# A change to a kernel

A Trainium2 kernel in raw Bass. Each change is traced through the code before it is run; then its result is given, and at the end why.

## The inputs

From the reference program:

~~~python
D_MODEL = 1024
BATCH = 1
SEQ = 1024
DEPTH = 2
DEC_BATCH = 8
DEC_SEQ = 16
PAST_LEN = 512
CHUNK = 64
N_MIXERS = 2
N_HGRN_LAYERS = (DEPTH + 1) // 2
N_GLA_LAYERS = DEPTH // 2
HGRN_EXPAND = 128
HGRN_HEADS = D_MODEL // HGRN_EXPAND
HGRN_DK = HGRN_EXPAND
HGRN_DV = D_MODEL // HGRN_HEADS
HGRN_FDIM = HGRN_HEADS * HGRN_DK
GLA_HEADS = 4
GLA_KEY_DIM = D_MODEL // 2
GLA_VAL_DIM = D_MODEL
GLA_DK = GLA_KEY_DIM // GLA_HEADS
GLA_DV = GLA_VAL_DIM // GLA_HEADS
GLA_GATE_RANK = 16
GLA_GATE_NORMALIZER = 16.0
D_FF = 2816
CONV_WIDTH = 3
ALPHA = (2.0 * DEPTH) ** 0.25
BETA = (8.0 * DEPTH) ** -0.25
LN_EPS = 1e-5
RMS_EPS = 1e-6
kernel_name = "hgrn2_gla_convffn_streaming_step"
~~~

The reference program's inputs, by name, type and shape:

~~~text
x_prompt: float32 [1, 1024, 1024]
x_sample: float32 [8, 16, 1024]
state_hgrn: float32 [1, 8, 8, 128, 128]
state_gla: float32 [1, 8, 4, 128, 256]
state_ffn_conv: float32 [2, 8, 2, 2816]
lb_param: float32 [3, 1024]
hgrn_w_in: float32 [1, 1024, 4096]
hgrn_w_out: float32 [1, 1024, 1024]
hgrn_norm_g: float32 [1, 128]
gla_w_in: float32 [1, 1024, 3088]
gla_w_gk2: float32 [1, 16, 512]
gla_b_gk2: float32 [1, 512]
gla_w_out: float32 [1, 1024, 1024]
gla_norm_g: float32 [1, 256]
ln_mix_g: float32 [2, 1024]
ln_mix_b: float32 [2, 1024]
ffn_w_up: float32 [2, 1024, 5632]
ffn_conv_w: float32 [2, 3, 2816]
ffn_conv_b: float32 [2, 2816]
ffn_w_down: float32 [2, 2816, 1024]
ln_ffn_g: float32 [2, 1024]
ln_ffn_b: float32 [2, 1024]
~~~

## The kernel

This version passes the check below. Parts that the changes do not touch are left out, as marked.

~~~python
import concourse.bass as bass
from concourse import mybir
from contextlib import ExitStack
P = 128
D = 1024
KD = D // P
PROMPT, STREAMS, STREAM_T = 1024, 8, 16
T = PROMPT + STREAMS * STREAM_T
NT = T // P
PT = PROMPT // P
CH = 384
NC = T // CH
TPC = CH // P
# ... lines 14 to 19 stand in the diff
ALPHA = 4.0 ** 0.25
LN_EPS, RMS_EPS = 1e-5, 1e-6
LEVELS = [64, 32, 16, 8, 4, 2, 1]
NL = len(LEVELS)
DEC_FROM = LEVELS.index(STREAM_T // 2)
UNIT = 1024
ROWS = 2 * STREAMS + 4
TAILS = 2 + 2 * STREAMS
# ... lines 28 to 30 left out
U_H = 0
U_WH = U_H + 4 * HEADS_H
U_F0 = U_WH + 8
U_R = U_F0 + 6 * GROUPS
U_G = U_R + 1
U_WG = U_G + 6 * HEADS_G
U_F1 = U_WG + 8
class Signal:
    def __init__(self, sem, per, base=0):
        self.sem, self.per, self.base = sem, per, base
    def at(self, i, k):
        return i * self.per + (self.base + k)
    def layer(self, n, passes):
        return Signal(self.sem, self.per, n * self.per * passes)
def build(nc, A, out):
# ... lines 46 to 48 left out
    with ExitStack() as ctx:
# ... lines 50 to 66 left out
        eps_rms = place("eps_rms", [P, 1], F32)
# ... lines 68 to 71 left out
        xt_hi = place("xt_hi", [P, KD, T], F32R)
        xt_lo = place("xt_lo", [P, KD, T], F32R)
        tm = place("tm", [P, NT, D], F32)
        ring_hi, ring_lo, ring_raw = [], [], []
# ... lines 76 to 81 left out
        att = {}
# ... lines 83 to 120 left out
        rt = tm[0:RANK, :, D - P:D]
# ... lines 122 to 139 left out
        bank = [ctx.enter_context(nc.psum_tensor(f"bank{i}", [P, 512], F32)) for i in range(8)]
        x2_dram = nc.dram_tensor("x2_scratch", (T, D), F32, kind="Internal").ap()
        def sem(name):
            return ctx.enter_context(nc.semaphore(name))
        const_in = sem("const_in")
        x_in = [sem(f"x_in{t}") for t in range(NT)]
        slot_in = [sem(f"slot_in{s}") for s in range(6)]
# ... lines 147 to 155 left out
        ln_std = sem("ln_std")
# ... lines 157 to 163 stand in the diff
        lnrow_in = sem("lnrow_in")
        prep = sem("prep")
# ... lines 166 to 181 stand in the diff
                        g=("z_proj", "z_abs", "z_min", "z_exp", "z_log", "scan_in", "k_ready"))
# ... lines 183 to 186 left out
        SIG = {"h": {k: Signal(sem(f"att_{k}"), v) for k, v in attention_signals("h", DV_H).items()}, "g": {}}
# ... lines 188 to 190 left out
        def ffn_signals():
            s = dict(a_pe=3, a_out=3, conv=3, gelu=1, b_pe=3, mult=3, h_hi=1, h_lo=1, prev=1, tail=2)
            sig = {k: Signal(sem(f"f_{k}"), v) for k, v in s.items()}
            sig["down"] = Signal(sem("f_down"), 2 * NT)
# ... lines 195 to 202 stand in the diff
        tails_dma = sem("tails_dma")
        def blocks(tile, m, n_tokens):
# ... lines 205 to 223 stand in the diff
        WR = 3 * D
# ... lines 225 to 253 left out
        def _(sp):
# ... lines 255 to 258 left out
            for r in range(3):
                sp.dma_start(att["h"]["lb"][:, :, r], A["lb_param"][r].rearrange("(h p) -> p h", p=P)).then_inc(const_in, 16)
            for t in range(NT):
                src = A["x_prompt"][0, t * P:(t + 1) * P, :] if t < PT else A["x_sample"].rearrange("b s d -> (b s) d")
# ... lines 263 to 275 stand in the diff
                        sp.wait_ge(S["vg_pe"].sem, S["vg_pe"].at(i - 1, S["vg_pe"].per))
                    for part, col in ((0, K["vc"]), (1, K["gc"])):
# ... lines 278 to 282 left out
                        sp.wait_ge(S["z_proj"].sem, S["z_proj"].at(i - 1, 3))
                    sp.dma_start(tile["wgk"][:, :], A["gla_w_gk2"][0][:, bass.ds(i * P, P)]).then_inc(S["wgk_in"].sem, 16)
# ... lines 285 to 294 left out
                sp.wait_ge(S["s0new"].sem, S["s0new"].at(i, STREAMS))
                sp.dma_start(K["stream_out"][:, bass.ds(i, 1), :, :].rearrange("b o k v -> k (b o) v"),
                             tile["s0"][:, :, :]).then_inc(S["stream_out"].sem, 16)
            def out_unit(w, u):
                half, kp = u // 4, u % 4
                sp.dma_start(ring_raw[u % 6][:, :].rearrange("p (k n) -> p k n", k=2),
# ... lines 301 to 307 stand in the diff
                    out_unit(w, u)
# ... lines 309 to 321 left out
            def up_units(layer, j, waits):
                F = {k: v.layer(layer, NFF) for k, v in FSIG.items()}
                for u in range(2):
                    for part, done in ((0, "a_pe"), (1, "b_pe")):
                        if waits:
                            sp.wait_ge(F[done].sem, (j * 2 + (u - 2)) * 3 + (F[done].base + 3))
                        sp.dma_start(ring_raw[2 * u + part][:, :].rearrange("p (k n) -> p k n", k=KD),
                                     A["ffn_w_up"][layer][:, bass.ds(j * (2 * P) + (part * FF + u * P), P)]
# ... lines 330 to 336 stand in the diff
                                 ).then_inc(slot_in[4 + u], 16)
            def lnrows(layer, kind, dst):
                for j, name in enumerate((f"ln_{kind}_g", f"ln_{kind}_b")):
# ... lines 340 to 368 left out
            sp.wait_ge(SIG["h"]["stream_out"].sem, SIG["h"]["stream_out"].at(HEADS_H, 0))
            ffn(0)
# ... lines 371 to 377 stand in the diff
                sp.dma_start(x2_dram[t * P:(t + 1) * P, :], tm[:, t, :]).then_inc(x2_out, 16)
            sp.dma_start(att["g"]["norm"][:, :], A["gla_norm_g"][0].partition_broadcast(P)).then_inc(const_in, 16)
# ... lines 380 to 401 left out
        def _(pool):
# ... lines 403 to 430 left out
            with pool.Fori(0, HEADS_H) as i:
                head_units(KIND["h"], i)
# ... lines 433 to 439 stand in the diff
            pool.memset(att["g"]["qz"][:, :, :], 0.0).then_inc(start_pool, 1)
            with pool.Fori(0, HEADS_G) as i:
# ... lines 442 to 445 left out
        def _(pe):
            def mm3(dst, w_hi, w_lo, x_hi, x_lo, start, stop):
                nc.tensor.matmul(dst, w_hi, x_hi, start=start, stop=False)
                nc.tensor.matmul(dst, w_hi, x_lo, start=False, stop=False)
                return nc.tensor.matmul(dst, w_lo, x_hi, start=False, stop=stop)
            def project_feature_major(slot, b0, done, width=P, before=None):
                for c in range(NC):
                    if before:
                        before(c)
                    for k in range(KD):
                        last = mm3(bank[b0 + c][0:width, 0:CH],
                                   ring_hi[slot][:, k * width:(k + 1) * width], ring_lo[slot][:, k * width:(k + 1) * width],
                                   xt_hi[:, k, c * CH:(c + 1) * CH], xt_lo[:, k, c * CH:(c + 1) * CH],
                                   k == 0, k == KD - 1)
                    last.then_inc(done, 1)
            def transpose_tile(t, job):
                for hf in range(2):
                    if job + hf >= 2:
                        pe.wait_ge(tj_lo, job + hf - 1)
                    for k in range(4):
                        kk = 4 * hf + k
# ... lines 467 to 476 stand in the diff
                    pe.wait_ge(unit_split, U + 1)
                    if not first:
# ... lines 479 to 489 stand in the diff
                        for x, t in enumerate(tiles):
                            last = nc.tensor.transpose(bank[b][:, x * P:(x + 1) * P], tile["c0"][:, t * P:(t + 1) * P], ident[:, :])
                        last.then_inc(S["kt_pe"].sem, 1)
                    for t in range(NT):
                        last = nc.tensor.matmul(bank[7][:, t:t + 1], tile["c1"][:, t * P:(t + 1) * P], ones[:, :],
                                                start=True, stop=True)
# ... lines 496 to 503 left out
                        last.then_inc(S["kvp_pe"].sem, 1)
# ... lines 505 to 509 left out
                        last = nc.tensor.matmul(bank[7][:, 0:dv], tile["qz"][:, s, :], tile["s0"][:, s, :],
                                                start=False, stop=(s == STREAMS - 1))
                    last.then_inc(S["odec_pe"].sem, 1)
                    wait("vz", p, 1)
                    for jb, b in zip(range(npj), (3, 4) if n == "h" else (5, 6, 3, 4)):
                        if n == "g":
                            wait("chain", p, (jb + 1) * per_job)
                        last = nc.tensor.matmul(bank[b][:, :], tile["kt"][:, PT, :],
# ... lines 518 to 536 stand in the diff
                    wait("qh", p, 1)
                    wait("o_add", p, 1)
                    if n == "g":
                        wait("s0new", p, STREAMS)
                    for jb in range(npj):
                        if jb >= 2:
                            wait("o_add", p, 1 + (jb - 1) * per_job)
                        for x in range(per_job):
# ... lines 545 to 547 left out
                            if c > 0:
                                last = nc.tensor.matmul(dst, tile["qh"][:, c * P:(c + 1) * P], tile["chain"][:, c - 1, :],
                                                        start=False, stop=True)
# ... lines 551 to 586 stand in the diff
                pe.wait_ge(S["final"].sem, S["final"].at(heads, 0))
# ... lines 588 to 607 left out
                for t in (NT - 2, NT - 1):
                    pe.wait_ge(ln_done, 2 * layer * NT + t + 1)
# ... lines 610 to 622 stand in the diff
                        pe.wait_ge(unit_split, unit + (2 * u + 1))
# ... lines 624 to 631 left out
                        pe.wait_ge(F["mult"].sem, F["mult"].at(f, 0))
# ... lines 633 to 666 left out
                pe.wait_ge(F["mult"].sem, F["mult"].at(NFF - 1, 3))
# ... lines 668 to 698 left out
        def _(act):
            def activate(*a, **k):
                return nc.scalar.activation(*a, **k)
# ... lines 702 to 706 left out
            def ln_rstd(t, n):
                act.wait_ge(ln_moments, n + 1)
                activate(log_var[:, t:t + 1], moments[:, t, 1:2], ACT.Ln, bias=eps_ln[:, :]).then_inc(ln_log, 1)
# ... lines 710 to 718 stand in the diff
                    return slice(c * CH, (c + 1) * CH)
                def token_keys():
                    p = i - 1
                    for jb, (b, t0, t1) in enumerate(((6, 0, 4), (3, 4, 8), (4, 8, 9))):
# ... lines 723 to 772 stand in the diff
                            activate(tile["c0"][:, cols(c)], bank[c][:, 0:CH], ACT.Abs, bias=tile["bcol"][:, :]
                                     ).then_inc(S["z_abs"].sem, 1)
                        wait("z_abs", i, 3)
# ... lines 776 to 825 stand in the diff
                job = job0 + 2 * NT
                for t in range(NT + 2):
                    if t < NT:
                        ln_rstd(t, 2 * layer * NT + t)
                    if t >= 2:
                        act.wait_ge(w_done, (2 * layer + 1) * NT + t - 1)
# ... lines 832 to 838 stand in the diff
                    f = j * 2 + u
                    for c in range(NC):
# ... lines 841 to 899 left out
        def _(dve):
            V = nc.vector
# ... lines 902 to 921 left out
            def attention(K, i, first, last_):
                n, dv = K["n"], K["dv"]
                S, tile = SIG[n], att[n]
                def wait(name, it, k):
                    dve.wait_ge(S[name].sem, S[name].at(it, k))
                def cols(c):
# ... lines 928 to 942 stand in the diff
                        V.tensor_scalar(tile["c1"][:, :], tile["c1"][:, :], tile["span"][:, bass.ds(i, 1), 0],
                                        tile["floor"][:, bass.ds(i, 1), 0], ALU.mult, ALU.add).then_inc(S["forget"].sem, 1)
# ... lines 945 to 947 left out
                        src = tile["c0"]
# ... lines 949 to 951 left out
                            V.tensor_scalar(tile["c1"][:, cols(c)], bank[c][:, 0:CH], tile["bcol"][:, :], 0.0,
                                            ALU.add, ALU.min).then_inc(S["z_min"].sem, 1)
                        wait("z_min", i, 3)
                        wait("z_log", i, 1)
                        V.tensor_tensor(tile["c1"][:, :], tile["c1"][:, :], tile["c0"][:, :], ALU.subtract
                                        ).then_inc(S["scan_in"].sem, 1)
                        wait("scan_in", i, 1)
                        src = tile["c1"]
                    V.tensor_tensor_scan(tile["b"][:, :], keep[:, :], src[:, :], 0.0, ALU.mult, ALU.add).then_inc(S["scanned"].sem, 1)
                    wait("scanned", i, 1)
                    def sub(x):
# ... lines 963 to 977 stand in the diff
                                        ALU.mult).then_inc(S["lvl"].sem, 1)
# ... lines 979 to 1003 stand in the diff
                    decay(x)
                wait("lvl_pe", i, NL - 1)
                wait("pred", i, preds_after(NL - 3))
                V.tensor_tensor(tile["c1"][:, :], tile["q"][:, :], tile["k"][:, :], ALU.mult).then_inc(S["prod"].sem, 1)
                place_scores(NL - 2)
                wait("lvl_pe", i, NL)
# ... lines 1010 to 1021 stand in the diff
                V.tensor_copy(tile["dec"][:, PT:PT + STREAMS],
                              tile["e"][:, PROMPT:T].rearrange("p (s n) -> p s n", n=STREAM_T)[:, :, STREAM_T - 1]
                              ).then_inc(S["dec"].sem, 1)
                wait("qh", i, 1)
                for s in range(STREAMS):
                    last = V.tensor_copy(tile["qz"][:, s, s * STREAM_T:(s + 1) * STREAM_T],
                                         tile["qh"][:, PROMPT + s * STREAM_T:PROMPT + (s + 1) * STREAM_T])
                last.then_inc(S["qz"].sem, 1)
                wait("kh_exp", i, 1)
                V.tensor_tensor(tile["c0"][:, :], tile["c0"][:, :], tile["k"][:, :], ALU.mult).then_inc(S["kh"].sem, 1)
# ... lines 1032 to 1035 left out
                def wait(name, it, k):
                    dve.wait_ge(S[name].sem, S[name].at(it, k))
# ... lines 1038 to 1055 left out
                                       ALU.mult, ALU.add).then_inc(S["o_add"].sem, 1)
# ... lines 1057 to 1062 left out
                                           ALU.mult, ALU.add).then_inc(S["s0new"].sem, 1)
            def add_diagonal(K, p):
# ... lines 1065 to 1067 left out
                for c in range(PT):
                    jb, x = c // per_job, c % per_job
                    if x == 0:
# ... lines 1071 to 1093 stand in the diff
                job = job0 + 2 * NT
                dve.wait_ge(lnrow_in, 32 * (2 * layer + 1))
                for half in range(2):
                    for t in range(NT + (2 if half else 0)):
# ... lines 1098 to 1109 left out
                        if half == 1 and t >= 2:
# ... lines 1111 to 1123 stand in the diff
                dve.wait_ge(params_rd, layer + 1)
# ... lines 1125 to 1154 left out
                        V.tensor_tensor(x, x, bank[3 + c][:, 0:CH], ALU.mult).then_inc(F["mult"].sem, 1)
# ... lines 1156 to 1164 left out
                def group(j, g, down):
# ... lines 1166 to 1172 left out
                    if down:
                        for t in range(NT):
                            if t == 0:
                                dve.wait_ge(AD.sem, AD.at(j - 1, 0))
# ... lines 1177 to 1183 stand in the diff
                    group(j + 1, 0, True)
                dve.wait_ge(AD.sem, AD.at(GROUPS - 1, 0))
# ... lines 1186 to 1246 left out
    level = _np.zeros((P, NL * 64), _np.float32)
# ... lines 1248 to 1270 left out
~~~

## The check

Each version is built for the chip and then run in the instruction-level simulator with its race detector on. The run must end, and the outputs must be finite and agree with the reference within bounds. A version can fail by a data race, a semaphore race, a deadlock, NaN or inf, wrong values, a read of memory that it has not written, or a refusal by the build. The simulator fills memory that was never written with NaN and refuses most reads of bytes that still belong to an earlier tile. The race detector takes semaphore waits and drains, with what follows from them, as order. Queue order serves between TensorE's matmuls and transposes, except in the row-tile case below; on another engine it does not order a compute instruction's write after an earlier compute instruction's read, whatever the distance. It also counts as data races, when nothing orders them, two engines on one PSUM bank and 32-partition quadrant, reads included; two matmuls from different row tiles of one tiling mode into one bank and quadrant; and two Pool instructions in which different Q7 cores both read or both write the same 16 partitions, the cores being counted from each operand's start partition. A wait on an engine's compute instruction covers its earlier compute instructions. Most reads of SBUF or PSUM bytes last written under another tensor's name are refused, padding included.

## Change 1, to the kernel above

~~~diff
--- before.py
+++ after.py
@@ -14,6 +14,7 @@
 FF = 2816
 NFF = FF // P
 GROUPS = NFF // 2
+DOWN_ALL = GROUPS * 2 * NT + 1
 HEADS_H, HEADS_G = 8, 4
 DV_H, DV_G = 128, 256
 RANK = 16
@@ -157,7 +158,6 @@
         ln_step = sem("ln_step")
         ln_a = sem("ln_apply")
         ln_done = sem("ln_done")
-        scaled = sem("scaled")
         res_in = [sem(f"res_in{t}") for t in range(NT)]
         x2_out = sem("x2_out")
         y_out = sem("y_out")
@@ -166,16 +166,14 @@
         start_dve = sem("start_dve")
         start_pool = sem("start_pool")
         def attention_signals(n, dv):
-            tpj = 512 // (2 * dv)
-            nvg = -(-NT // tpj)
             npj = PT * dv // 512
             s = dict(
                 q_proj=3, k_proj=3, z_proj=3, q_sig=3, k_sig=3, q_ready=3, k_ready=1, g_act=1,
                 log_f=1, z_abs=3, z_min=3, z_exp=1, z_log=1, scan_in=1, scanned=1,
-                sub=NL, exp=NL, lvl=NL, lvl_pe=NL, pred=NL + 4, e=1, dec=1, prod=1, qh=1, qz=1, kh_sub=2, kh_exp=1,
+                sub=NL, exp=NL, lvl=NL, lvl_pe=NL, pred=2 * NL + NL - DEC_FROM, e=1, dec=1, prod=1, qh=1, qz=1, kh_sub=2, kh_exp=1,
                 kh=1, kt_pe=3, kt=3, dots_pe=1, dots=1, vz=1, kvp_pe=npj, chain=PT, odec_pe=1,
-                kvd_pe=npj, s0new=STREAMS, o_pe=npj, o_add=NT, squares=NT, lss=1, rstd=1, final=NT,
-                gated=2 if n == "h" else 1, vg_pe=nvg, vg=nvg, forget=2,
+                kvd_pe=npj, s0new=STREAMS, o_pe=npj, o_add=NT, squares=NT, lss=1, rstd=1, gated_o=1, final=1,
+                gated=2 if n == "h" else 1, vg_pe=NT, vg=NT, forget=2,
             )
             s.update(s0_in=16, state_out=16, stream_out=16)
             only = dict(h=("q_sig", "k_sig", "log_f", "forget"),
@@ -195,8 +193,10 @@
             sig["added"] = Signal(sem("f_added"), 2 * NT)
             return sig
         FSIG = ffn_signals()
+        def ffn_sums(layer):
+            return (Signal(FSIG["down"].sem, 2 * NT, layer * DOWN_ALL + 1),
+                    Signal(FSIG["added"].sem, 2 * NT, layer * (DOWN_ALL - 1 + NT) + NT))
         rows_sem = sem("rows_in")
-        params_pe = sem("params_pe")
         params_rd = sem("params_ready")
         tails_pe = sem("tails_pe")
         tails_cp = sem("tails_copied")
@@ -205,19 +205,25 @@
             return tile[:, 0:n_tokens].rearrange("p (g w) -> p g w", w=2 * m)
         def level_tokens(level):
             return T if level >= DEC_FROM else PROMPT
-        def merged(n_vg):
-            order = []
-            for j in range(n_vg):
-                order.append(("vg", j))
-                order += [("level", x) for x in range(j * NL // n_vg, (j + 1) * NL // n_vg)]
-            return order
+        MERGED = [("level", 0), ("vg", 0), ("vg", 1)]
+        for x in range(1, NL):
+            MERGED += [("level", x), ("vg", x + 1)]
+        MERGED += [("vg", t) for t in range(NL + 1, NT)]
+        def vg_dst(dv, t):
+            slots = 2 * 512 // (2 * dv)
+            c = (t % slots) * 2 * dv
+            return bank[6 + c // 512][:, c % 512:c % 512 + 2 * dv]
+        def scores(x, t):
+            if t == PT:
+                return bank[4 + x % 2][:, 0:P]
+            return bank[2 * (x % 2) + t // 4][:, (t % 4) * P:(t % 4 + 1) * P]
         def preds_after(x):
-            return x + 1 + max(0, x - DEC_FROM + 1)
+            return 2 * (x + 1) + max(0, x - DEC_FROM + 1)
         KIND = {
-            "h": dict(n="h", heads=HEADS_H, dv=DV_H, tpj=2, unit0=U_H, units=4, scale=1.0, w=A["hgrn_w_in"][0],
+            "h": dict(n="h", heads=HEADS_H, dv=DV_H, first="k", second="q", unit0=U_H, units=4, scale=1.0, w=A["hgrn_w_in"][0],
                       qc=0, kc=D, vc=2 * D, gc=3 * D, state_in=A["state_hgrn"][0], state_out=out["hgrn_p"][0, 0],
                       stream_out=out["hgrn_s"][0]),
-            "g": dict(n="g", heads=HEADS_G, dv=DV_G, tpj=1, unit0=U_G, units=6, scale=1.0 / 16.0, w=A["gla_w_in"][0],
+            "g": dict(n="g", heads=HEADS_G, dv=DV_G, first="q", second="k", unit0=U_G, units=6, scale=1.0 / 16.0, w=A["gla_w_in"][0],
                       qc=0, kc=D // 2, vc=D, gc=2 * D, state_in=A["state_gla"][0], state_out=out["gla_p"][0, 0],
                       stream_out=out["gla_s"][0]),
         }
@@ -263,13 +269,14 @@
                 sp.dma_start(tm[:, t, :], src).then_inc(x_in[t], 16)
             def attention(K, i, first):
                 S, w, dv, tile = SIG[K["n"]], K["w"], K["dv"], att[K["n"]]
-                for s, col, done, cnt in ((0, K["qc"], "q_proj", 3), (1, K["kc"], "k_proj", 3)):
+                for s, x, cnt in ((0, K["first"], 3), (1, K["second"], 3)):
+                    src = w[:, bass.ds(i * P + K[x + "c"], P)].rearrange("(k p) n -> p k n", p=P)
+                    done = x + "_proj"
                     if not first:
                         sp.wait_ge(S[done].sem, S[done].at(i - 1, cnt))
                     elif K["n"] == "g" and s == 0:
                         sp.wait_ge(S["r_pe"].sem, 3)
-                    sp.dma_start(ring_raw[s][:, :].rearrange("p (k n) -> p k n", k=KD),
-                                 w[:, bass.ds(i * P + col, P)].rearrange("(k p) n -> p k n", p=P)).then_inc(slot_in[s], 16)
+                    sp.dma_start(ring_raw[s][:, :].rearrange("p (k n) -> p k n", k=KD), src).then_inc(slot_in[s], 16)
                 kk = UNIT // (2 * dv)
                 for u in range(KD // kk):
                     if not first and u == 0:
@@ -301,7 +308,8 @@
                              w[kp * 2 * P:(kp + 1) * 2 * P, half * 512:(half + 1) * 512].rearrange("(k p) n -> p k n", p=P)
                              ).then_inc(slot_in[u % 6], 16)
             def out_units_first(S, w, heads):
-                for u, (done, cnt) in enumerate((("q_proj", 3), ("k_proj", 3), ("vg_pe", S["vg_pe"].per))):
+                first, second = ("k_proj", "q_proj") if S is SIG["h"] else ("q_proj", "k_proj")
+                for u, (done, cnt) in enumerate(((first, 3), (second, 3), ("vg_pe", NT))):
                     sp.wait_ge(S[done].sem, S[done].at(heads - 1, cnt))
                     out_unit(w, u)
                 for u in range(3, 6):
@@ -330,7 +338,7 @@
                                      .rearrange("(k p) n -> p k n", p=P)).then_inc(slot_in[2 * u + part], 16)
             def down_units(layer, j, waits):
                 if waits:
-                    dn = FSIG["down"].layer(layer, GROUPS)
+                    dn = ffn_sums(layer)[0]
                     sp.wait_ge(dn.sem, dn.at(j - 1, 2 * NT))
                 for u in range(2):
                     sp.dma_start(ring_raw[4 + u][:, :], A["ffn_w_down"][layer][bass.ds(j * (2 * P) + u * P, P), :]
@@ -371,7 +379,7 @@
             sp.wait_ge(FSIG["a_pe"].sem, NFF * 3)
             sp.dma_start(ring_raw[0][:, 0:KD * RANK].rearrange("p (k n) -> p k n", k=KD),
                          A["gla_w_in"][0][:, WR:WR + RANK].rearrange("(k p) n -> p k n", p=P)).then_inc(slot_in[0], 16)
-            sp.wait_ge(FSIG["down"].sem, GROUPS * 2 * NT)
+            sp.wait_ge(FSIG["down"].sem, DOWN_ALL)
             sp.wait_ge(ln_done, 2 * NT)
             sp.wait_ge(tails_dma, 32)
             for t in range(NT):
@@ -433,7 +441,7 @@
             out_units(slot_base["wh"], U_WH)
             ffn_units(slot_base["f0"], U_F0)
             split(U_R, 0, 16 * (slot_base["r"][0] + 1), KD * RANK)
-            pool.wait_ge(FSIG["down"].sem, GROUPS * 2 * NT)
+            pool.wait_ge(FSIG["down"].sem, DOWN_ALL)
             pool.wait_ge(ln_done, 2 * NT)
             pool.wait_ge(tails_dma, 32)
             pool.memset(att["g"]["a"][:, :, :], 0.0)
@@ -467,10 +475,10 @@
                         last = nc.tensor.transpose(bank[4 + hf][:, k * P:(k + 1) * P], tm[:, t, kk * P:(kk + 1) * P], ident[:, :])
                     last.then_inc(tj_done, 1)
             def attention(K, i, first, last_):
-                n, dv, tpj = K["n"], K["dv"], K["tpj"]
+                n, dv = K["n"], K["dv"]
                 S, tile = SIG[n], att[n]
                 U = i * K["units"] + K["unit0"]
-                nvg, npj = S["vg_pe"].per, S["kvp_pe"].per
+                npj = S["kvp_pe"].per
                 def wait(name, it, k):
                     pe.wait_ge(S[name].sem, S[name].at(it, k))
                 if not last_:
@@ -479,11 +487,11 @@
                         wait("pred", i - 1, S["pred"].per)
                     def chunk_ready(c):
                         pe.wait_ge(tj_lo, 2 * TPC * (c + 1))
-                    project_feature_major(0, 0, S["q_proj"].sem, before=(chunk_ready if first and n == "h" else None))
+                    project_feature_major(0, 0, S[K["first"] + "_proj"].sem, before=(chunk_ready if first and n == "h" else None))
                 if not first:
                     p = i - 1
                     wait("kh", p, 1)
-                    wait("vg", p, nvg)
+                    wait("vg", p, NT)
                     if last_:
                         wait("pred", p, S["pred"].per)
                     for jb, (b, tiles) in enumerate(((6, range(0, 4)), (3, range(4, 8)), (4, range(8, 9)))):
@@ -518,19 +526,19 @@
                                                 tile["vz"][:, :, :].rearrange("p s v -> p (s v)")[:, jb * 512:(jb + 1) * 512],
                                                 start=True, stop=True)
                         last.then_inc(S["kvd_pe"].sem, 1)
+                if n == "g" and not last_:
+                    pe.wait_ge(S["wgk_in"].sem, S["wgk_in"].at(i, 16))
+                    pe.wait_ge(S["rt"].sem, 3)
+                    for c in range(NC):
+                        wait("q_ready", i, c + 1)
+                        nc.tensor.matmul(bank[c][:, 0:CH].rearrange("p (t n) -> p t n", n=P), tile["wgk"][:, :],
+                                         rt[:, c * TPC:(c + 1) * TPC, :], start=True, stop=True).then_inc(S["z_proj"].sem, 1)
                 if not last_:
                     pe.wait_ge(unit_split, U + 2)
                     if not first:
                         wait("s0new", i - 1, STREAMS)
                         wait("chain", i - 1, PT)
-                    project_feature_major(1, 3, S["k_proj"].sem)
-                    if n == "g":
-                        pe.wait_ge(S["wgk_in"].sem, S["wgk_in"].at(i, 16))
-                        pe.wait_ge(S["rt"].sem, 3)
-                        for c in range(NC):
-                            wait("q_ready", i, c + 1)
-                            nc.tensor.matmul(bank[c][:, 0:CH].rearrange("p (t n) -> p t n", n=P), tile["wgk"][:, :],
-                                             rt[:, c * TPC:(c + 1) * TPC, :], start=True, stop=True).then_inc(S["z_proj"].sem, 1)
+                    project_feature_major(1, 3, S[K["second"] + "_proj"].sem)
                 if not first:
                     p = i - 1
                     wait("chain", p, PT)
@@ -551,36 +559,33 @@
                         last.then_inc(S["o_pe"].sem, 1)
                 if not last_:
                     kk = UNIT // (2 * dv)
-                    for what, x in merged(nvg):
+                    slots = 512 // dv
+                    for what, x in MERGED:
                         if what == "vg":
                             if x == 0:
                                 pe.wait_ge(unit_split, U + K["units"])
-                                if not first:
-                                    wait("o_add", i - 1, NT)
-                            if x >= 2:
-                                wait("vg", i, x - 1)
-                            for y, t in enumerate(range(x * tpj, min(NT, (x + 1) * tpj))):
-                                dst = bank[6 + x % 2][:, y * 2 * dv:(y + 1) * 2 * dv]
-                                for k in range(KD):
-                                    s, c = 2 + k // kk, (k % kk) * 2 * dv
-                                    xh, xl = xt_hi[:, k, t * P:(t + 1) * P], xt_lo[:, k, t * P:(t + 1) * P]
-                                    last = mm3(dst, xh, xl, ring_hi[s][:, c:c + 2 * dv], ring_lo[s][:, c:c + 2 * dv],
-                                               k == 0, k == KD - 1)
+                            if x < slots and x % (slots // 2) == 0 and not first:
+                                wait("o_add", i - 1, NT - PT // 2 if x == 0 and n == "h" else NT)
+                            if x >= slots:
+                                wait("vg", i, x - slots + 1)
+                            dst = vg_dst(dv, x)
+                            for k in range(KD):
+                                s, c = 2 + k // kk, (k % kk) * 2 * dv
+                                xh, xl = xt_hi[:, k, x * P:(x + 1) * P], xt_lo[:, k, x * P:(x + 1) * P]
+                                last = mm3(dst, xh, xl, ring_hi[s][:, c:c + 2 * dv], ring_lo[s][:, c:c + 2 * dv],
+                                           k == 0, k == KD - 1)
                             last.then_inc(S["vg_pe"].sem, 1)
                         else:
-                            m, c = LEVELS[x], tile["c0"] if x % 2 == 0 else tile["c1"]
+                            c = tile["c0"] if x % 2 == 0 else tile["c1"]
                             if x == 0:
                                 wait("k_sig" if n == "h" else "k_ready", i, 3 if n == "h" else 1)
                                 wait("q_ready" if n == "h" else "z_min", i, 3)
                             wait("lvl", i, x + 1)
-                            if x >= 3:
-                                wait("pred", i, preds_after(x - 3))
+                            if x >= 2:
+                                wait("pred", i, preds_after(x - 2))
                             for t in range(PT + (1 if x >= DEC_FROM else 0)):
                                 ct = c[:, t * P:(t + 1) * P]
-                                dst = bank[x % 3][:, t * 64:(t + 1) * 64] if t < PT else bank[3 + x % 3][:, 0:64]
-                                last = nc.tensor.matmul(dst.rearrange("p (g w) -> p g w", w=m), ct,
-                                                        ct.rearrange("p (g w) -> p g w", w=2 * m)[:, :, m:2 * m],
-                                                        start=True, stop=True)
+                                last = nc.tensor.matmul(scores(x, t), ct, ct, start=True, stop=True)
                             last.then_inc(S["lvl_pe"].sem, 1)
             def out_projection(layer, unit0, job0):
                 S, heads = (SIG["h"], HEADS_H) if layer == 0 else (SIG["g"], HEADS_G)
@@ -610,13 +615,13 @@
                     transpose_tile(t, job + 2 * t)
             def ffn(layer, unit0, job0, job_next):
                 F = {k: v.layer(layer, NFF) for k, v in FSIG.items()}
-                DN, AD = FSIG["down"].layer(layer, GROUPS), FSIG["added"].layer(layer, GROUPS)
+                DN, AD = ffn_sums(layer)
                 pe.wait_ge(rows_sem, 48 * (layer + 1))
                 pe.wait_ge(w_added, (2 * layer + 2) * NT)
                 for f in range(NFF):
                     last = nc.tensor.transpose(bank[3][:, f * ROWS:(f + 1) * ROWS], rows_in[:, f * P:(f + 1) * P],
                                                ident[0:ROWS, 0:ROWS])
-                last.then_inc(params_pe, 1)
+                last.then_inc(DN.sem, 1)
                 def up(j, unit, first=False):
                     for u in range(2):
                         f = j * 2 + u
@@ -710,9 +715,8 @@
                 act.wait_ge(ln_log, n + 1)
                 activate(inv_std[:, t:t + 1], log_var[:, t:t + 1], ACT.Exp, scale=-0.5).then_inc(ln_std, 1)
             def attention(K, i, first, last_):
-                n, dv, tpj = K["n"], K["dv"], K["tpj"]
+                n, dv = K["n"], K["dv"]
                 S, tile = SIG[n], att[n]
-                nvg = S["vg_pe"].per
                 def wait(name, it, k):
                     act.wait_ge(S[name].sem, S[name].at(it, k))
                 def cols(c):
@@ -723,50 +727,70 @@
                         wait("kt_pe", p, jb + 1)
                         activate(tile["kt"][:, t0:t1, :], bank[b][:, 0:(t1 - t0) * P].rearrange("p (t n) -> p t n", n=P),
                                  ACT.Copy).then_inc(S["kt"].sem, 1)
+                def level(x):
+                    m, c = LEVELS[x], tile["c0"] if x % 2 == 0 else tile["c1"]
+                    v = blocks(c, m, level_tokens(x))
+                    wait("sub", i, x + 1)
+                    activate(v[:, :, 0:m], v[:, :, 0:m], ACT.Exp, scale=-K["scale"])
+                    activate(v[:, :, m:2 * m], v[:, :, m:2 * m], ACT.Exp, scale=K["scale"]).then_inc(S["exp"].sem, 1)
+                def squares():
+                    p = i - 1
+                    for x, t in enumerate([PT] + list(range(PT))):
+                        wait("o_add", p, x + 1)
+                        if x > 0:
+                            wait("squares", p, x)
+                        activate(tile["junk"][:, :], tile["v"][:, t, :], ACT.Square, accum_out=tile["ss"][:, t:t + 1]
+                                 ).then_inc(S["squares"].sem, 1)
+                def rms():
+                    p = i - 1
+                    wait("squares", p, NT)
+                    activate(tile["lss"][:, :], tile["ss"][:, :], ACT.Ln, scale=1.0 / dv, bias=eps_rms[:, :]).then_inc(S["lss"].sem, 1)
+                    wait("lss", p, 1)
+                    activate(tile["rstd"][:, :], tile["lss"][:, :], ACT.Exp, scale=-0.5).then_inc(S["rstd"].sem, 1)
+                def take_vg(t):
+                    wait("vg_pe", i, t + 1)
+                    if t == 0 and not first:
+                        wait("gated_o", i - 1, 1)
+                        wait("squares", i - 1, NT)
+                    src = vg_dst(dv, t)
+                    activate(tile["v"][:, t, :], src[:, 0:dv], ACT.Copy)
+                    activate(tm[:, t, bass.ds(i * dv, dv)], src[:, dv:2 * dv], ACT.Copy).then_inc(S["vg"].sem, 1)
+                if not first:
+                    wait("vg", i - 1, NT)
+                    g = tm[:, :, bass.ds((i - 1) * dv, dv)]
+                    if n == "h":
+                        activate(tile["gt"][:, :, :], g, ACT.Sigmoid).then_inc(S["g_act"].sem, 1)
+                    else:
+                        activate(g, g, ACT.Silu).then_inc(S["g_act"].sem, 1)
                 if n == "h":
                     if not first:
                         token_keys()
                     if not last_:
                         if not first:
                             wait("kvd_pe", i - 1, S["kvd_pe"].per)
-                            wait("vg", i - 1, nvg)
-                        for name, dst, b0 in (("q", tile["c0"], 0), ("k", tile["c1"], 3)):
-                            for c in range(NC):
-                                wait(name + "_proj", i, c + 1)
-                                activate(dst[:, cols(c)], bank[b0 + c][:, 0:CH], ACT.Sigmoid).then_inc(S[name + "_sig"].sem, 1)
-                    if not first:
-                        if last_:
-                            wait("vg", i - 1, nvg)
-                        activate(tile["gt"][:, :, :], tm[:, :, bass.ds((i - 1) * dv, dv)], ACT.Sigmoid).then_inc(S["g_act"].sem, 1)
-                    if not last_:
-                        wait("forget", i, 2)
-                        wait("q_ready", i, 3)
+                        for c in range(NC):
+                            wait("k_proj", i, c + 1)
+                            activate(tile["c1"][:, cols(c)], bank[c][:, 0:CH], ACT.Sigmoid).then_inc(S["k_sig"].sem, 1)
+                        wait("forget", i, 1)
                         activate(tile["c0"][:, :], tile["c1"][:, :], ACT.Ln).then_inc(S["log_f"].sem, 1)
+                        level(0)
+                        for c in range(NC):
+                            wait("q_proj", i, c + 1)
+                            activate(tile["q"][:, cols(c)], bank[3 + c][:, 0:CH], ACT.Sigmoid).then_inc(S["q_sig"].sem, 1)
                 else:
                     if not last_:
                         if not first:
                             wait("qh", i - 1, 1)
-                            wait("vg", i - 1, nvg)
                         for c in range(NC):
                             wait("q_proj", i, c + 1)
                             activate(tile["q"][:, cols(c)], bank[c][:, 0:CH], ACT.Copy, scale=float(P) ** -0.5
                                      ).then_inc(S["q_ready"].sem, 1)
+                        activate(tile["bcol"][:, :], tile["bgk"][:, bass.ds(i, 1)], ACT.Copy).then_inc(S["bcol"].sem, 1)
                     if not first:
                         token_keys()
                     if not last_:
-                        for c in range(NC):
-                            wait("k_proj", i, c + 1)
-                            last = activate(tile["k"][:, cols(c)], bank[3 + c][:, 0:CH], ACT.Copy)
-                        last.then_inc(S["k_ready"].sem, 1)
-                    if not first:
-                        if last_:
-                            wait("vg", i - 1, nvg)
-                        g = tm[:, :, bass.ds((i - 1) * dv, dv)]
-                        activate(g, g, ACT.Silu).then_inc(S["g_act"].sem, 1)
-                    if not last_:
                         if not first:
                             wait("kvd_pe", i - 1, S["kvd_pe"].per)
-                        activate(tile["bcol"][:, :], tile["bgk"][:, bass.ds(i, 1)], ACT.Copy).then_inc(S["bcol"].sem, 1)
                         wait("bcol", i, 1)
                         for c in range(NC):
                             wait("z_proj", i, c + 1)
@@ -776,50 +800,30 @@
                         activate(tile["c0"][:, :], tile["c0"][:, :], ACT.Exp, scale=-1.0).then_inc(S["z_exp"].sem, 1)
                         wait("z_exp", i, 1)
                         activate(tile["c0"][:, :], tile["c0"][:, :], ACT.Ln, bias=ones[:, :]).then_inc(S["z_log"].sem, 1)
-                def level(x):
-                    m, c = LEVELS[x], tile["c0"] if x % 2 == 0 else tile["c1"]
-                    v = blocks(c, m, level_tokens(x))
-                    wait("sub", i, x + 1)
-                    activate(v[:, :, 0:m], v[:, :, 0:m], ACT.Exp, scale=-K["scale"])
-                    activate(v[:, :, m:2 * m], v[:, :, m:2 * m], ACT.Exp, scale=K["scale"]).then_inc(S["exp"].sem, 1)
-                def head_norm():
-                    p = i - 1
-                    for x, t in enumerate([PT] + list(range(PT))):
-                        wait("o_add", p, x + 1)
-                        if x > 0:
-                            wait("squares", p, x)
-                        activate(tile["junk"][:, :], tile["v"][:, t, :], ACT.Square, accum_out=tile["ss"][:, t:t + 1]
-                                 ).then_inc(S["squares"].sem, 1)
-                    wait("squares", p, NT)
-                    activate(tile["lss"][:, :], tile["ss"][:, :], ACT.Ln, scale=1.0 / dv, bias=eps_rms[:, :]).then_inc(S["lss"].sem, 1)
-                    wait("lss", p, 1)
-                    activate(tile["rstd"][:, :], tile["lss"][:, :], ACT.Exp, scale=-0.5).then_inc(S["rstd"].sem, 1)
+                        level(0)
+                        for c in range(NC):
+                            wait("k_proj", i, c + 1)
+                            last = activate(tile["k"][:, cols(c)], bank[3 + c][:, 0:CH], ACT.Copy)
+                        last.then_inc(S["k_ready"].sem, 1)
+                if not first:
+                    squares()
                 if last_:
-                    head_norm()
+                    rms()
                     return
-                order = merged(nvg)
-                order.remove(("level", 0))
-                level(0)
-                if not first:
-                    head_norm()
-                for what, x in order:
-                    if what == "level":
-                        level(x)
-                        continue
-                    wait("vg_pe", i, x + 1)
-                    if x == 0 and not first:
-                        wait("final", i - 1, NT)
-                    t0, t1 = x * tpj, min(NT, (x + 1) * tpj)
-                    src = bank[6 + x % 2][:, 0:(t1 - t0) * 2 * dv].rearrange("p (t n) -> p t n", n=2 * dv)
-                    activate(tile["v"][:, t0:t1, :], src[:, :, 0:dv], ACT.Copy)
-                    activate(tm[:, t0:t1, bass.ds(i * dv, dv)], src[:, :, dv:2 * dv], ACT.Copy).then_inc(S["vg"].sem, 1)
-                wait("scanned", i, 1)
+                for t in range(NL - 1):
+                    level(t + 1)
+                    if t == 0 and not first:
+                        rms()
+                    take_vg(t)
                 if not first:
                     wait("o_add", i - 1, NT)
                     act.wait_ge(S["state_out"].sem, S["state_out"].at(i - 1, 16))
                 activate(tile["e"][:, :], tile["b"][:, :], ACT.Exp, scale=K["scale"]).then_inc(S["e"].sem, 1)
+                take_vg(NL - 1)
                 wait("kh_sub", i, 2)
                 activate(tile["c0"][:, :], tile["c0"][:, :], ACT.Exp, scale=-K["scale"]).then_inc(S["kh_exp"].sem, 1)
+                for t in range(NL, NT):
+                    take_vg(t)
             def out_projection(layer, job0):
                 for t in range(NT):
                     take_transposed(t, job0 + 2 * t)
@@ -832,7 +836,7 @@
                         take_transposed(t - 2, job + 2 * (t - 2))
             def ffn(layer, job_next):
                 F = {k: v.layer(layer, NFF) for k, v in FSIG.items()}
-                DN = FSIG["down"].layer(layer, GROUPS)
+                DN, _ = ffn_sums(layer)
                 def wait(name, f, k):
                     act.wait_ge(F[name].sem, F[name].at(f, k))
                 def tile(j, u, g, first=False):
@@ -928,15 +932,10 @@
                     return slice(c * CH, (c + 1) * CH)
                 if not first:
                     p = i - 1
-                    per_job = 512 // dv
+                    gate(K, p)
                     wait("dots_pe", p, 1)
                     V.tensor_copy(tile["dot"][:, :], bank[7][:, 0:NT]).then_inc(S["dots"].sem, 1)
                     chain_tail(K, p)
-                if not last_ and n == "h":
-                    for c in range(NC):
-                        wait("q_sig", i, c + 1)
-                        V.tensor_tensor(tile["q"][:, cols(c)], bank[c][:, 0:CH], tile["c0"][:, cols(c)], ALU.mult
-                                        ).then_inc(S["q_ready"].sem, 1)
                 if not last_:
                     if n == "h":
                         wait("k_sig", i, 3)
@@ -963,15 +962,19 @@
                         m, c = LEVELS[x], tile["c0"] if x % 2 == 0 else tile["c1"]
                         if x >= 2:
                             wait("lvl_pe", i, x - 1)
-                            wait("pred", i, preds_after(x - 3) if x >= 3 else 0)
+                            if x >= 3:
+                                wait("pred", i, preds_after(x - 3))
                         b = blocks(tile["b"], m, level_tokens(x))
                         V.tensor_tensor(blocks(c, m, level_tokens(x)), b, b[:, :, m - 1:m].to_broadcast([P, b.shape[1], 2 * m]),
                                         ALU.subtract).then_inc(S["sub"].sem, 1)
                     def decay(x):
                         m, c = LEVELS[x], tile["c0"] if x % 2 == 0 else tile["c1"]
                         v = blocks(c, m, level_tokens(x))
-                        if x == 0 and n == "g":
-                            wait("k_ready", i, 1)
+                        if x == 0:
+                            if n == "g":
+                                wait("k_ready", i, 1)
+                            else:
+                                wait("q_ready", i, 3)
                         wait("exp", i, x + 1)
                         V.tensor_tensor(v[:, :, 0:m], v[:, :, 0:m], blocks(tile["k"], m, level_tokens(x))[:, :, 0:m], ALU.mult)
                         V.tensor_tensor(v[:, :, m:2 * m], v[:, :, m:2 * m], blocks(tile["q"], m, level_tokens(x))[:, :, m:2 * m],
@@ -979,25 +982,34 @@
                     def place_scores(x):
                         m = LEVELS[x]
                         mask = level_mask[:, x * 64:(x + 1) * 64].rearrange("p (g w) -> p g w", w=m)
-                        parts = [(0, PT, bank[x % 3][:, :])]
+                        parts = [(0, 4, bank[2 * (x % 2)]), (4, 8, bank[2 * (x % 2) + 1])]
                         if x >= DEC_FROM:
-                            parts.append((PT, NT, bank[3 + x % 3][:, 0:64]))
+                            parts.append((PT, NT, bank[4 + x % 2]))
                         for t0, t1, ps in parts:
                             nt = t1 - t0
                             dst = tile["a"][:, t0:t1, :].rearrange("p t (g w) -> p t g w", w=2 * m)[:, :, :, m:2 * m]
+                            src = ps[:, 0:nt * P].rearrange("p (t g w) -> p t g w", t=nt, w=2 * m)[:, :, :, m:2 * m]
                             msk = mask.unsqueeze(1).to_broadcast([P, nt, 64 // m, m])
-                            V.copy_predicated(dst, msk, ps.rearrange("p (t g w) -> p t g w", t=nt, w=m)).then_inc(S["pred"].sem, 1)
+                            V.copy_predicated(dst, msk, src).then_inc(S["pred"].sem, 1)
                     sub(0)
+                    if n == "h":
+                        for c in range(NC):
+                            wait("q_sig", i, c + 1)
+                            V.tensor_tensor(tile["q"][:, cols(c)], bank[3 + c][:, 0:CH], tile["q"][:, cols(c)], ALU.mult
+                                            ).then_inc(S["q_ready"].sem, 1)
+                    decay(0)
                 if not first:
                     add_diagonal(K, i - 1)
                 if not last_:
-                    decay(0)
                     sub(1)
                 if not first:
-                    gate_and_norm(K, i - 1)
+                    apply_gate(K, i - 1)
+                if not last_:
+                    decay(1)
+                if not first:
+                    apply_rms(K, i - 1)
                 if last_:
                     return
-                decay(1)
                 for x in range(2, NL):
                     sub(x)
                     place_scores(x - 2)
@@ -1010,12 +1022,12 @@
                 wait("pred", i, preds_after(NL - 2))
                 bp = tile["b"][:, 0:PROMPT].rearrange("p (t n) -> p t n", n=P)
                 bs = tile["b"][:, PROMPT:T].rearrange("p (s n) -> p s n", n=STREAM_T)
-                V.tensor_tensor(tile["c0"][:, 0:PROMPT].rearrange("p (t n) -> p t n", n=P), bp,
-                                bp[:, :, P - 1:P].to_broadcast([P, PT, P]), ALU.subtract).then_inc(S["kh_sub"].sem, 1)
                 V.tensor_tensor(tile["c0"][:, PROMPT:T].rearrange("p (s n) -> p s n", n=STREAM_T), bs,
                                 bs[:, :, STREAM_T - 1:STREAM_T].to_broadcast([P, STREAMS, STREAM_T]), ALU.subtract
                                 ).then_inc(S["kh_sub"].sem, 1)
                 place_scores(NL - 1)
+                V.tensor_tensor(tile["c0"][:, 0:PROMPT].rearrange("p (t n) -> p t n", n=P), bp,
+                                bp[:, :, P - 1:P].to_broadcast([P, PT, P]), ALU.subtract).then_inc(S["kh_sub"].sem, 1)
                 wait("e", i, 1)
                 V.tensor_tensor(tile["qh"][:, :], tile["q"][:, :], tile["e"][:, :], ALU.mult).then_inc(S["qh"].sem, 1)
                 V.tensor_copy(tile["dec"][:, 0:PT], tile["e"][:, 0:PROMPT].rearrange("p (t n) -> p t n", n=P)[:, :, P - 1])
@@ -1071,23 +1083,28 @@
                         dve.wait_ge(S["o_pe"].sem, S["o_pe"].at(p, jb + 1))
                     V.scalar_tensor_tensor(tile["v"][:, c, :], tile["v"][:, c, :], tile["dot"][:, c:c + 1],
                                            bank[6 + jb % 2][:, x * dv:(x + 1) * dv], ALU.mult, ALU.add).then_inc(S["o_add"].sem, 1)
-            def gate_and_norm(K, p):
+            def gate(K, p):
                 n, dv = K["n"], K["dv"]
                 S, tile = SIG[n], att[n]
                 g = tm[:, :, bass.ds(p * dv, dv)]
-                def wait(name, k):
-                    dve.wait_ge(S[name].sem, S[name].at(p, k))
-                wait("g_act", 1)
+                dve.wait_ge(S["g_act"].sem, S["g_act"].at(p, 1))
                 if n == "h":
                     V.tensor_tensor(g, g, tile["gt"][:, :, :], ALU.mult).then_inc(S["gated"].sem, 1)
-                    wait("gated", 1)
+                    dve.wait_ge(S["gated"].sem, S["gated"].at(p, 1))
                 V.tensor_tensor(g, g, tile["norm"][:, :].unsqueeze(1).to_broadcast([P, NT, dv]), ALU.mult).then_inc(S["gated"].sem, 1)
-                wait("gated", 2 if n == "h" else 1)
-                wait("rstd", 1)
-                for t in range(NT):
-                    gt = tm[:, t, bass.ds(p * dv, dv)]
-                    V.scalar_tensor_tensor(gt, tile["v"][:, t, :], tile["rstd"][:, t:t + 1], gt, ALU.mult, ALU.mult
-                                           ).then_inc(S["final"].sem, 1)
+            def apply_gate(K, p):
+                dv, S, tile = K["dv"], SIG[K["n"]], att[K["n"]]
+                g = tm[:, :, bass.ds(p * dv, dv)]
+                dve.wait_ge(S["gated"].sem, S["gated"].at(p, S["gated"].per))
+                dve.wait_ge(S["o_add"].sem, S["o_add"].at(p, NT))
+                V.tensor_tensor(g, g, tile["v"][:, :, :], ALU.mult).then_inc(S["gated_o"].sem, 1)
+            def apply_rms(K, p):
+                dv, S, tile = K["dv"], SIG[K["n"]], att[K["n"]]
+                g = tm[:, :, bass.ds(p * dv, dv)]
+                dve.wait_ge(S["gated_o"].sem, S["gated_o"].at(p, 1))
+                dve.wait_ge(S["rstd"].sem, S["rstd"].at(p, 1))
+                V.tensor_tensor(g, g, tile["rstd"][:, :].unsqueeze(2).to_broadcast([P, NT, dv]), ALU.mult
+                                ).then_inc(S["final"].sem, 1)
             def out_projection(layer, job0):
                 for t in range(NT):
                     take_transposed(t, job0 + 2 * t)
@@ -1111,13 +1128,13 @@
                             take_transposed(t - 2, job + 2 * (t - 2))
                             scale_residual(t - 2, layer)
             def scale_residual(t, layer):
-                V.tensor_scalar(tm[:, t, :], tm[:, t, :], ALPHA, None, ALU.mult).then_inc(scaled, 1)
+                V.tensor_scalar(tm[:, t, :], tm[:, t, :], ALPHA, None, ALU.mult).then_inc(FSIG["added"].sem, 1)
             def ffn(layer, job_next):
                 F = {k: v.layer(layer, NFF) for k, v in FSIG.items()}
-                DN, AD = FSIG["down"].layer(layer, GROUPS), FSIG["added"].layer(layer, GROUPS)
+                DN, AD = ffn_sums(layer)
                 def wait(name, f, k):
                     dve.wait_ge(F[name].sem, F[name].at(f, k))
-                dve.wait_ge(params_pe, layer + 1)
+                dve.wait_ge(DN.sem, DN.at(0, 0))
                 V.tensor_copy(params[:, :, :], bank[3][:, 0:NFF * ROWS].rearrange("p (f r) -> p f r", r=ROWS)).then_inc(params_rd, 1)
                 for u in range(2):
                     V.memset(ax[u][:, 0:2], 0.0)
@@ -1177,7 +1194,6 @@
                             add_down(j - 1, t)
                     split(j * 2 + 1, 1, g)
                 group(0, 0, False)
-                dve.wait_ge(scaled, NT * (layer + 1))
                 with dve.Fori(0, GROUPS // 2) as pair:
                     j = pair * 2 + 1
                     group(j, 1, True)
~~~

### Trace

1. Hunks in order.
- `DOWN_ALL` = 11·18+1 = 199; `scaled` and `params_pe` removed; `ffn_sums` gives new bases on `f_down`, `f_added`.
- Signal counts: `pred` 2·7+7−3 = 18, `gated_o` 1, `final` 1, `vg_pe` and `vg` 9.
- `MERGED`, `vg_dst` (banks 6, 7), `scores` (banks 0–5), the first term of `preds_after` doubled; `first`/`second` swap k and q for h.
- SP: slot order, waits on `DOWN_ALL`. Pool: `DOWN_ALL`.
- PE: first projection into banks 0–2; z matmuls moved ahead; second projection into banks 3–5; one tile per vg job; full 128-column scores; parameter transposes increment `DN.sem`.
- ACT: gate activation at the top; k sigmoid, Ln into `c0`, `level(0)`, q sigmoid into `q`; `squares`, `rms`, `take_vg` interleaved.
- DVE: `gate` first; q multiply after `sub(0)`; `place_scores` on new banks; `kh_sub` reordered; `apply_gate`, `apply_rms`; `scale_residual` increments `f_added`; wait on `scaled` removed.

2. Do the FFN counts agree? Layer 0: `DN.base` = 1, so `dve.wait_ge(DN.sem, DN.at(0, 0))` is 1, the transposes' increment; 198 down increments follow, total 199 = `DOWN_ALL`. Layer 1: base 200. `AD.base` is 9 in layer 0, after nine `scale_residual` increments; layer 1 is 198+9+9 = 216. The removed wait on `scaled` is replaced by `dve.wait_ge(AD.sem, AD.at(j - 1, 0))`, which is 9 at j = 1. The counts match.

3. Does `pred` total 18? `place_scores` makes two increments per level and a third for x ≥ 3: 14+4 = 18; `preds_after(6)` = 14+4 = 18. PE level x reuses the banks of level x−2 behind `wait("pred", i, preds_after(x - 2))`: x = 2 needs 2, x = 5 needs `preds_after(3)` = 9, which includes the bank 5 read. Closed.

4. Score operands. `scores(x, t)` writes 128 fp32 columns at (t%4)·128, inside one bank; each matmul has `start=True, stop=True`, so cleared bits harm nothing. The source view [P, nt, 64/m, m] matches `dst` and `msk`; one input lies in PSUM. All four column blocks are written before the read.

5. Is `c0` free for the Ln (h)? The wait drops from `forget` 2 and `q_ready` 3 to `wait("forget", i, 1)`. Increment 1 is the printed `tensor_scalar` on `c1`, if it is the first of the two; the second lies in lines 945 to 947, which are left out. ACT's read of `c1` beside that second instruction is harmless if it only reads `c1`; the lines do not show it. Among the earlier readers of `c0` are PE's key transposes, covered by `wait("kt_pe", p, jb + 1)` in `token_keys`. DVE's `sub(1)` writes `c1` after `decay(0)` waits `exp` 1, an ACT instruction later than the Ln.

6. Does the q sigmoid overwrite `tile["q"]` under a reader? DVE's last readers in head i−1 are the `prod` and `qh` multiplies. ACT has waited `forget` of head i, a later DVE instruction, which covers both. DVE then reads `bank[3 + c]` after `wait("q_sig", i, c + 1)`, so ACT has left that bank. PE level 0 (banks 0, 1) waits `k_sig` 3 and `q_ready` 3; later levels on banks 2–5 follow in PE order. For g, `k_ready` 1 and `z_min` 3 precede level 0; the `z_abs` reads precede `k_ready` on ACT.

7. Is there a wait cycle for h? ACT `level(0)` needs `sub` 1, which DVE issues after `log_f` and the scan, before the `q_sig` waits. PE's second projection waits `s0new` and `chain`, produced in `chain_tail` before DVE's `k_sig` wait. `gate` waits `g_act`, which needs only ACT's own `vg` 9. ACT's k sigmoid waits `kvd_pe`, which does not depend on it. Then: PE o matmuls, level 0 after `lvl` 1; DVE `add_diagonal`, `sub(1)`, `apply_gate`; ACT `squares`, `level(1)`, `rms`, `take_vg(0)`; DVE `decay(1)`, `apply_rms`. Every wait has an earlier producer.

8. Cycle in the merged loop? PE order: L0, v0, v1, L1, v2, L2, v3 … L6, v7, v8. ACT order: L1, v0, L2, v1 … L6, v5, e, v6, `kh_exp`, v7, v8. For g, slots = 2: PE v2 waits `vg` 1; PE v3 waits `vg` 2, which follows ACT L2, which needs `sub(2)`, which needs `lvl_pe` 1. PE v7 waits `vg` 6, after ACT L6, needing `lvl_pe` 5. PE v8 waits `vg` 7, issued before `kh_exp`. No cycle, and for g tile x uses bank 6 + x%2 whole, freed by `vg` x−1.

9. Banks of vg for h. dv = 128, slots = 1024//256 = 4, c = (t%4)·256:
- t = 0: bank 6, columns 0:256; t = 1: bank 6, 256:512.
- t = 2, 3: bank 7; t = 4, 5: bank 6; t = 8: bank 6.
Question: does PE write tile 1 while ACT reads tile 0 in the same bank? PE's only waits at x = 1: `x == 0` false; `x < slots and x % (slots // 2) == 0` gives 1 % 2 = 1, false; `x >= slots` false. So 24 matmuls into bank 6 start directly after `last.then_inc(S["vg_pe"].sem, 1)` of tile 0. ACT's `take_vg(0)` waits `wait("vg_pe", i, t + 1)` = 1 and reads `src[:, 0:dv]` and `src[:, dv:2 * dv]` of bank 6 on all 128 partitions. For head 0 it has no further wait; `level(1)` before it needs `sub` 2, which follows `decay(0)` and depends on no PE work after v0. For later heads `gated_o`, `squares` and `rms` depend on o matmuls issued before `MERGED`. Nothing places ACT's read after `vg_pe` 2, and nothing places PE's tile 1 after `vg` 1. The Trainium skill, "PSUM — Partial Sum Buffer", states that two engines on one bank and quadrant collide even on disjoint columns, and that the guard must go by bank, not address. The old code gave each job a whole bank, `bank[6 + x % 2]`. The pair is unordered on every schedule: a bank conflict in head 0 of layer 0.

10. The same pattern recurs. Tile 3 in bank 7 has no wait against `take_vg(2)`: L2 waits `lvl` 3, which covers ACT up to L2, hence only v0. Tile 4 waits `vg` 1, and L3's `lvl` 4 covers v1, which closes that pair. Tile 5 against `take_vg(4)` in bank 6 waits `vg` 2 only, and is open.

11. Remaining places. PE v0 for h waits `o_add` 5: the stream tile plus c = 0..3 in bank 6; v2 waits 9 before bank 7. `take_vg(0)` overwrites `v` after `gated_o` and `squares` 9. `apply_rms` works on the columns of head i−1, disjoint from the `tm` writes of ACT's `take_vg`. PE's `S["final"].at(heads, 0)` equals heads·1 plus the base, which is 0 for h and 8 for g. The prompt `kh_sub` writes `c0`, read by PE level 6; the wait after `wait("lvl_pe", i, NL)` precedes it. The removed `wait("scanned", i, 1)` is covered by `sub` waits in `level`.

12. Weighing. Counts agree, no wait cycle appears, and no operand looks illegal. The bank 6 sharing between PE's tile 1 and ACT's `take_vg(0)` is certain and arises in the first head, ahead of any output comparison. The unseen `forget` lines could only add an earlier race of the same kind. The forecast is a data race by PSUM bank conflict.

Verdict before the run: it fails with a data race (chance of passing: 5 in 100).

### Result

The version failed with a data race.

~~~text
PsumBankConflict: PSUM bank conflict (core 0): Activation READ(bank6) and the earlier PE WRITE(bank6) both use PSUM bank 6, partitions 0-31, and nothing orders them: the earlier instruction is PE instruction #267 and engine Activation is only synchronized with PE instructions through #248.
Prior Instruction I-1322 :  PE Matmult out=[dt.float32@bank6_set+256:[[512, 128], [1, 256]]] in=[dt.float32r@ring_hi3_72_set+512:[[1024, 128], [1, 256]], dt.float32r@xt_hi_60_set+7040:[[9216, 128], [1, 128]]] start_tensor_calc=False stop_tensor_calc=False tile_size=(128, 128) tile_position=(0, 0) 
Current Instruction I-7846 : ACT Activation wait:S[att_vg_pe]>=1 out=[dt.float32@h_v_90_set:[[1152, 128], [1, 128]]] in=[dt.float32@bank6_set:[[512, 128], [1, 128]], 0, 1, 0] func=ActivationFunctionType.Copy 
~~~

## Trying a fix

Step 9 found this, step 10 its repeats. The message's Activation instruction is `take_vg(0)`, behind `att_vg_pe` at 1, reading bank 6 columns 0:128; PE's write at +256 is tile 1. A repair must free whole banks, not slots, before PE reuses them.

~~~diff
--- before.py
+++ after.py
@@ -211,7 +211,5 @@
         MERGED += [("vg", t) for t in range(NL + 1, NT)]
         def vg_dst(dv, t):
-            slots = 2 * 512 // (2 * dv)
-            c = (t % slots) * 2 * dv
-            return bank[6 + c // 512][:, c % 512:c % 512 + 2 * dv]
+            return bank[6 + t % 2][:, 0:2 * dv]
         def scores(x, t):
             if t == PT:
@@ -560,5 +558,5 @@
                 if not last_:
                     kk = UNIT // (2 * dv)
-                    slots = 512 // dv
+                    slots = 2
                     for what, x in MERGED:
                         if what == "vg":
~~~

Tiles alternate between banks 6 and 7; from tile 2 on PE waits `vg` x - 1, so ACT has left the bank. The old outputs stay guarded: tile 0 waits `o_add` 5 for bank 6, tile 1 waits 9 for bank 7. The h waits now match g, whose order step 8 found acyclic, and no signal total changes. The main risk is a second fault hidden by this early stop, in the reordered gating, the FFN counts or the unseen lines. Chance of passing: 71 in 100.

The patched version passed the check.

The pass confirms that alternating whole banks cures the conflict and leaves no failure in the check; the patched version was not run on a chip. "The h waits now match g" holds for the `vg` waits only: after the first head, tile 0 waits `o_add` 5 for h and 9 for g. The patch gives up four-tile packing for h. A `vg` wait of x before each odd tile is another place, not run.

## Why change 1 failed

The rule is in the message and in the Trainium skill, "PSUM — Partial Sum Buffer": two engines may not use one bank and quadrant at once, even on disjoint columns. Before the change each job had a whole bank, `bank[6 + x % 2]`, and from the third job on PE waited for ACT's copy of the job two before it.

By that page, an overlap on a chip raises `PSUM_COLLISION` and colliding reads return wrong data; overlap is likely here, not run.

The trace in hindsight. Step 9 decided it, naming in head 0 the pair that the run reported.

The further pairs of step 10 (tile 3 against `take_vg(2)`, tile 5 against `take_vg(4)`) recount as open. So do two that it does not list: tile 7 against `take_vg(6)` in bank 7, and tile 8 against `take_vg(5)` in bank 6, since tile 8 waits `vg` 5 and PE's last level covers ACT only through `take_vg(4)`. The patched version closes all four.

Step 5 rested on the left-out second `forget` instruction, and step 7 on left-out producers (likely in `chain_tail`, and before `kvd_pe`). The patched version touches neither `wait("forget", i, 1)` nor the ACT and DVE order, so its pass shows, for the simulator only, that both doubts are harmless.

To carry over. When a change packs several matmul results into column ranges of one PSUM bank and signals each separately, list the bank of each consecutive result. Check that the next result's matmuls are ordered against the other engine's read of the previous one by bank and quadrant, not by column.
